# A change to a kernel

A Trainium2 kernel in raw Bass. Each change is traced through the code before it is run; then its result is given, and at the end why.

## The inputs

From the reference program:

~~~python
D_MODEL = 1024
BATCH = 1
SEQ = 512
DEPTH = 2
GRID_W = 64
CTX_LEN = 256
HEAD_DIM = 64
GROUP_W = D_MODEL // 4
A_HEADS = GROUP_W // HEAD_DIM
A_KV = A_HEADS // 2
B_HEADS = GROUP_W // HEAD_DIM
B_KV = B_HEADS // 2
F_CH = 64
F_GROUPS = GROUP_W // F_CH
R_HEADS = GROUP_W // HEAD_DIM
MIX_W = 4 * GROUP_W
Q_BLOCK = 128
WINDOW = 128
RET_CHUNK = 128
ROPE_THETA = 10000.0
FF_DIM = -(-8 * D_MODEL // (3 * 256)) * 256
ALPHA = (2.0 * DEPTH) ** 0.25
BETA = (8.0 * DEPTH) ** -0.25
NORM_EPS = 1e-6
NEG_INF = -1e30
F32 = jnp.float32
SPLITS = (A_HEADS * HEAD_DIM, A_KV * HEAD_DIM, A_KV * HEAD_DIM,
          B_HEADS * HEAD_DIM, B_KV * HEAD_DIM, B_KV * HEAD_DIM,
          F_GROUPS * F_CH,
          GROUP_W, GROUP_W, GROUP_W, GROUP_W)
SPLIT_IDX = tuple(int(i) for i in np.cumsum(SPLITS)[:-1])
IN_W = sum(SPLITS)
kernel_name = 'hybrid_parallel_group_dit_block'
_drawn_inputs = setup_inputs
def setup_inputs(seed: int = 0) -> dict:
    key = jax.random.key(seed)
    ks = jax.random.split(key, 20)
    D = D_MODEL
    def nrm(k, shape, s):
        return jax.random.normal(k, shape, F32) * s
    gamma0 = 1.0 - 2.0 ** (-5.0 - jnp.arange(R_HEADS, dtype=F32))
    decay_logit = jnp.log(gamma0 / (1.0 - gamma0))
    return {
        'x': nrm(ks[0], (BATCH, SEQ, D), 1.0),
        'c': nrm(ks[1], (BATCH, D), 1.0),
        'ctx': nrm(ks[2], (BATCH, CTX_LEN, D), 1.0),
        'c_ctx': nrm(ks[3], (D,), 1.0),
        'w_mod': nrm(ks[4], (DEPTH, D, 6 * D), 0.5 * D ** -0.5),
        'b_mod': nrm(ks[5], (DEPTH, 6 * D), 0.02),
        'w_in': nrm(ks[6], (DEPTH, D, IN_W), D ** -0.5),
        'a_q_norm': 1.0 + nrm(ks[7], (DEPTH, HEAD_DIM), 0.02),
        'a_k_norm': 1.0 + nrm(ks[8], (DEPTH, HEAD_DIM), 0.02),
        'b_sink': nrm(ks[9], (DEPTH, B_HEADS), 0.5),
        'f_mix': nrm(ks[10], (DEPTH, F_GROUPS, F_CH, F_CH), F_CH ** -0.5),
        'r_decay': decay_logit[None, None, :] + nrm(ks[11], (DEPTH, 2, R_HEADS), 0.05),
        'r_gn_w': 1.0 + nrm(ks[12], (DEPTH, GROUP_W), 0.02),
        'w_out': nrm(ks[13], (DEPTH, MIX_W, D), BETA * MIX_W ** -0.5),
        'ln1_w': 1.0 + nrm(ks[14], (DEPTH, D), 0.02),
        'ln1_b': nrm(ks[15], (DEPTH, D), 0.02),
        'w_gate_up': nrm(ks[16], (DEPTH, D, 2 * FF_DIM), D ** -0.5),
        'w_down': nrm(ks[17], (DEPTH, FF_DIM, D), BETA * FF_DIM ** -0.5),
        'ln2_w': 1.0 + nrm(ks[18], (DEPTH, D), 0.02),
        'ln2_b': nrm(ks[19], (DEPTH, D), 0.02),
    }
def setup_inputs(seed=0):
    import zlib
    import numpy as np
    out = dict(_drawn_inputs(seed))
    spreads = {}
    factors = {'ctx': 3.921,
     'c_ctx': 2.954,
     'b_mod': 5.306,
     'a_q_norm': 33.922,
     'a_k_norm': 29.09,
     'b_sink': 25.64,
     'r_gn_w': 51.831}
    for name, (base, spread) in spreads.items():
        noise = np.random.default_rng([zlib.crc32(name.encode()), seed]).standard_normal(out[name].shape)
        drawn = base * np.exp(spread * noise) if base else spread * noise
        out[name] = __import__('jax').numpy.asarray(drawn.astype(out[name].dtype))
    for name, factor in factors.items():
        out[name] = (out[name] * factor).astype(out[name].dtype)
    return out
~~~

## The kernel

This version passes the check below. Parts that the changes do not touch are left out, as marked.

~~~python
from contextlib import ExitStack
import numpy as np
import concourse.bass as bass
from concourse import mybir
ALU = mybir.AluOpType
ACT = mybir.ActivationFunctionType
F32 = mybir.dt.float32
R32 = mybir.dt.float32r
AX = mybir.AxisListType.X
P = 128
D = 1024
DEPTH = 2
CTX, SEQ = 256, 512
TOK = CTX + SEQ
NT = TOK // P
# ... lines 16 to 19 left out
HALF = FC // 2
KC = D // P
# ... lines 22 to 24 left out
NEG = -1e30
RING = 8
LAT = list(range(CT, NT))
ALL = list(range(NT))
SEGMENTS = {"win": [4] * 9, "modB": [0] * 8, "modG": [0] * 4, "wout": [4] * 4,
            "gu0": [4] * HALF, "dn0": [4, 4, 3] * 2, "gu1": [4] * HALF, "dn1": [4, 4, 3] * 2}
# ... lines 31 to 36 stand in the diff
        order.append((l, "win"))
        if l == 0:
# ... lines 39 to 53 stand in the diff
            (0, 1): [(1, "modA", 2), (1, "modA", 3)] + [(1, "modB", i) for i in range(4)]
                    + [(1, "modG", i) for i in range(2)],
            (1, 0): [(1, "modC", 0), (1, "modC", 1)], (1, 1): []}
def streams_of(item):
    return 2 if item[0] < DEPTH - 1 or item[1] == "modA" else 1
def ffn_plan():
    when, unit = {}, 0
    for half, items in FFN_MODS.items():
        total = sum(4 * 2 * streams_of(item) for item in items)
        spent, when[half] = 0, [[] for _ in range(HALF)]
        for n, item in enumerate(items):
            for part in range(4):
                when[half][spent * (HALF - 2) // total].append((unit, n, item, part))
# ... lines 67 to 69 left out
FFN_WHEN = ffn_plan()
# ... lines 71 to 102 left out
def build(nc, x, c, ctx_in, c_ctx, w_mod, b_mod, w_in, a_q_norm, a_k_norm, b_sink, f_mix, r_decay,
# ... lines 104 to 106 left out
    with stack:
        base = (nc.sbuf_base + 63) // 64 * 64
        at = [base]
        def place(name, shape, dt=F32, offset=None):
            size = int(np.prod(shape[1:])) * 4
            if offset is None:
                offset = at[0]
                at[0] += (size + 31) // 32 * 32
            return nc.alloc_sbuf_tensor_at(name, shape, dt, offset=offset)
        X = place("resid", [P, NT, D])
        act_hi = place("act_hi", [P, KC, TOK], R32)
        HI_END = at[0]
        act_lo = place("act_lo", [P, KC, TOK], R32)
# ... lines 120 to 123 left out
        stage = place("stage", [P, 2, 2048])
        ring_hi = place("ring_hi", [P, RING, 512], R32)
        ring_lo = place("ring_lo", [P, RING, 512], R32)
        PR = at[0]
# ... lines 128 to 130 left out
        qk_attn = {"A": place("qk_A", [P, 3, TOK], offset=PR), "B": place("qk_B", [P, 3, TOK], offset=PR + 12288)}
        v_attn = {"A": place("v_A", [P, NT, P], offset=PR + 9216), "B": place("v_B", [P, NT, P], offset=PR + 21504)}
        q_ret = place("q_ret", [P, 2, TOK], offset=PR + 24576)
        k_ret = place("k_ret", [P, 2, TOK], offset=PR + 30720)
        v_ret = place("v_ret", [P, NT, 256], offset=PR + 36864)
        gate_ret = place("gate_ret", [P, 2, TOK], offset=PR + 43008)
        u_four = place("u_four", [P, 2, TOK], offset=PR + 49152)
        post = place("post", [P, 2, 512], offset=PR + 55296)
        rope_grid = place("rope_grid", [P, 4, 2, HD], offset=PR + 60160)
        pre = place("pre", [P, NT, 512], offset=BR)
# ... lines 141 to 145 left out
        delta = place("delta", [P, 1152], offset=PR + 55296)
        ctx_part = place("ctx_part", [P, 640], offset=PR + 60160)
        strip = [place("strip0", [P, 2, 896], offset=PR + 12288), place("strip1", [P, 2, 896], offset=BR)]
        strip_ctx = [place("strip_ctx0", [P, 2, 640], offset=PR + 19456), place("strip_ctx1", [P, 2, 640], offset=BR + 7168)]
        decayed = place("decayed", [P, 2, 2, 512], offset=PR)
        dft_a = place("dft_a", [P, 3, 2, 512], offset=PR)
        four_ab = place("four_ab", [P, NT, 512], offset=HI_END - 12288)
        chan = place("chan", [P, 2, P], offset=LO_END - 2048)
        mix_bd = place("mix_bd", [P, 2, P], offset=LO_END - 1024)
        o_ret = place("o_ret", [P, 2, TOK], offset=PR + 49152)
        gn_sq = place("gn_sq", [P, TOK], offset=PR + 8192)
# ... lines 157 to 162 stand in the diff
        hs_lo = place("hs_lo", [P, 3, TOK], R32, offset=PR + 49152)
        xn = place("xn", [P, 2, D], offset=PR + 39936)
        hbuf = place("hbuf", [P, 2, D], offset=PR + 48128)
        bc = place("bc", [P, 4, D], offset=BR)
        mod_stage = place("mod_stage", [P, 2, 2, 512], offset=PR + 39936)
        mod_acc_ffn = place("mod_acc_ffn", [P, 3, 2, 512], offset=PR + 48128)
        ident_r = place("ident_r", [P, P], R32)
        ident = ident_r[:, :].bitcast(F32)
        rope_seq = place("rope_seq", [P, 4, 2, HD])
        mask_r = place("mask_r", [P, 2, P], R32)
# ... lines 173 to 175 left out
        st = place("st", [P, NT, 34])
        c_row = place("c_row", [2 * KC, P], offset=PR + 56320)
        b_rows = place("b_rows", [DEPTH * 48, P], offset=PR + 56832)
        xnT = place("xnT", [P, KC, TOK], offset=PR)
        mod_rows = place("mod_rows", [P, 2, 512], offset=PR + 48128)
        start_mod = [place(f"start_mod{i}", [P, 2048], offset=(PR + 24576, LO_END - 12288, BR, BR + 8192)[i]) for i in range(4)]
        b_col = place("b_col", [P, DEPTH * 48])
        ones = place("ones", [P, 1])
        c_silu = place("c_silu", [P, 2, KC])
        c_pairs = place("c_pairs", [P, 2 * KC + 32])
        pick_row = place("pick_row", [P, 2])
        mod_col = place("mod_col", [P, 4, KC, 2])
        ssq = place("ssq", [P, NT, 6])
        rms = place("rms", [P, NT, 6])
# ... lines 190 to 196 left out
        sink_r = place("sink_r", [P, 8], R32)
# ... lines 198 to 205 left out
        ps = stack.enter_context(nc.psum_tensor("ps", [P, 8, 512], F32))
        sems = {}
        def sem(*name):
            key = "_".join(str(n) for n in name)
            if key not in sems:
                sems[key] = stack.enter_context(nc.semaphore(key))
            return sems[key]
        c_in, const_in, ident_in = sem("c_in"), sem("const_in"), sem("ident_in")
        x_in = [sem("x_in", i) for i in range(NT)]
        start_mod_in = [sem("start_mod_in", i) for i in range(4)]
# ... lines 216 to 221 stand in the diff
        fill_read = sem("fill_read")
        ffn_mod_in = [sem("ffn_mod_in", 0), sem("ffn_mod_in", 1)]
        ffn_mod_used = sem("ffn_mod_used")
        c_ready = sem("c_ready")
        N_CONST = 4
        def tiles_of(l):
# ... lines 228 to 231 left out
            return [(0, 384), (384, 384)] if l < DEPTH - 1 else [(CTX, SEQ)]
        def kv_only(l, b, t):
            return l == DEPTH - 1 and b < 2 and t < CT
        def pre_count(l, b, n):
            return sum(len(block_tiles(l, a)) for a in range(b)) + n + 1
        def unit_wait(e, u):
# ... lines 238 to 244 stand in the diff
        COL_NO = {item: n for n, item in enumerate([(0, "modA", i) for i in START_BLOCKS] + [(0, "modB", i) for i in range(4)]
                                                   + [(1, "modA", i) for i in range(4)] + [(1, "modB", i) for i in range(4)])}
        def cols_done(l, seg):
            return max(COL_NO[(l, seg, i)] for i in range(4)) + 1
        def col_slots(item):
            l, seg, i = item
# ... lines 251 to 254 left out
        GATE_NO = {(l, seg, i): 4 * l + 2 * s + i for l in range(DEPTH) for s, seg in enumerate(("modG", "modC")) for i in range(2)}
# ... lines 256 to 264 left out
        def acc_wait(e, l, seg, p, n, nt, last_slot):
            if n == nt - 1:
                e.wait_ge(ring_used, last_slot + 1)
            else:
                need(e, seg + "_acc", l, p * (nt - 1) + n + 1)
        def win_last_slot(l, b):
            return SLOT0[(l, "win")] + (8 * b + 7 if b < 4 else 35)
# ... lines 272 to 288 left out
        def hid_slot(p, j):
# ... lines 290 to 293 left out
            return act_hi[:, s, :], act_lo[:, s, :]
        def hid_slot_wait(e, l, p, j):
            n, depth = (p % 2) * HALF + j, 3 if p < 2 else 8
            if n >= depth:
                m = n - depth
                e.wait_ge(ring_used, dn_slot(l, p - p % 2 + m // HALF, m % HALF) + 1)
            elif p >= 2:
                e.wait_ge(ring_used, SLOT0[(l, "gu1")] + 4 * (HALF - 1) + n // 2 + 1)
        def attn_pairs(l):
            pairs = []
            for g in "AB":
# ... lines 305 to 307 left out
                elif ctx:
# ... lines 309 to 311 left out
                for t, b in queries:
                    if t < CT:
                        keys = [0, 1]
                    elif g == "A":
                        keys = ALL
                    else:
                        keys = [0, 1] + [k for k in (t - 1, t, t + 1) if CT <= k < NT]
                    pairs.append((g, t, b, keys))
# ... lines 320 to 324 left out
        def chunks_to(l, i, which=(0, 1, 2)):
            return sum(c in which for pair in attn_pairs(l)[:i] for c in range(chunks(pair)))
        def attn_columns(l):
            return {4 * n + 6: item for n, item in enumerate(FILL[:4])} if l == 0 else {}
# ... lines 329 to 344 left out
        def ffn_sum_chunk(half, n):
            last = max(f for f in range(HALF) for _, m, _, part in FFN_WHEN[half][f] if m == n and part == 3)
# ... lines 347 to 360 left out
        def signals(name, l):
# ... lines 362 to 369 left out
            return {
                "win_acc": sum(blocks) - 4, "gate_silu": 2 * len(token_parts(l)), "wout_acc": 2 * (nt - 1), "dn_acc": 4 * (nt - 1),
                "pre_ready": sum(blocks), "post_ready": sum(blocks), "qk_T": sum(blocks),
                "qk_read": sum(blocks), "ssq_ready": NT, "squares": NT, "rms_sd": NT, "qkw_in": 32 if l == 0 else 48, "qkw_set": 1, "sink_set": 1,
# ... lines 374 to 382 left out
                "hid_hi": 4 * HALF, "hid_split": 4 * HALF, "wout_read": 2 * nt, "dn_read": 4 * nt,
            }[name]
        def need(e, name, l, n):
            before = NORMS[:NORMS.index(l)] if isinstance(l, tuple) else range(l)
            e.wait_ge(sem(name), n + sum(signals(name, k) for k in before))
        block = stack.enter_context(nc.Block())
        @block.sync
        def _(sp):
            def send(u, src):
                if u >= 2:
                    unit_release_wait(sp, u - 2)
                sp.dma_start(stage[:, u % 2, 0:src[1]].rearrange(src[2], **src[3]), src[0]).then_inc(unit_in[u % 2], 16)
# ... lines 395 to 397 left out
            def send_paired(u, w):
                unit_release_wait(sp, u - 2)
                src = w.rearrange("(g a b d) c -> a d g b c", g=2, a=2, b=2)
                for a in range(2):
                    for g in range(2):
                        dst = stage[a * HD:(a + 1) * HD, u % 2, g * 1024:(g + 1) * 1024].rearrange("p (b c) -> p b c", b=2)
# ... lines 404 to 419 left out
            sp.dma_start(c_row[0:KC, :], c[0].rearrange("(k p) -> k p", p=P)).then_inc(c_in, 16)
            sp.dma_start(c_row[KC:2 * KC, :], c_ctx.rearrange("(k p) -> k p", p=P)).then_inc(c_in, 16)
# ... lines 422 to 440 left out
            for l, seg in ORDER:
                u0 = UNIT0[(l, seg)]
# ... lines 443 to 446 left out
                    for i in range(2):
                        gate_bias(l + 1, "modG", i)
                if seg in MOD_BLOCKS:
                    for i, b in enumerate(MOD_BLOCKS[seg]):
                        if seg == "modG":
                            gate_bias(l, seg, i)
# ... lines 453 to 459 stand in the diff
                            send(u0 + i, rows(w_in[l], 0, 8, 2048, 256))
                elif seg == "wout":
                    for i in range(4):
                        if i % 2:
                            send(u0 + i, rows(w_out[l], 4, 4, (i // 2) * 512, 512))
                        else:
                            send_paired(u0 + i, w_out[l, 0:512, (i // 2) * 512:(i // 2 + 1) * 512])
                elif seg[:2] == "gu":
                    f0 = HALF * int(seg[2])
                    dst = [stage[:, q, :].rearrange("p (k g c) -> p k g c", k=KC, g=2) for q in range(2)]
                    def send_gu(e, f):
                        for h in range(2):
                            sp.dma_start(dst[(u0 + e) % 2][:, :, h, :], gu_src(l, h, f)).then_inc(unit_in[(u0 + e) % 2], 16)
                    for f in range(HALF):
                        unit_release_wait(sp, u0 + f - 2)
                        send_gu(f, f0 + f)
                else:
                    f0 = HALF * int(seg[2])
                    for i in range(6):
                        k0 = f0 + 4 * (i % 3)
                        send(u0 + i, rows(w_down[l], k0, SEGMENTS[seg][i], (i // 3) * 512, 512))
            for n, t in enumerate(LAT):
# ... lines 482 to 485 left out
        def _(pool):
            def split(g, par, j, n_hi):
                nc.gpsimd.tensor_scalar(ring_hi[:, g % RING, :], stage[:, par, j * 512:(j + 1) * 512], 1.0, 0.0,
                                        ALU.mult, ALU.add).then_inc(w_hi, 1)
                pool.wait_ge(w_hi, n_hi)
                nc.gpsimd.tensor_tensor(ring_lo[:, g % RING, :], stage[:, par, j * 512:(j + 1) * 512],
                                        ring_hi[:, g % RING, :].bitcast(F32), ALU.subtract).then_inc(w_ready, 1)
            def attention(l):
                for i, (g, t, b, keys) in enumerate(attn_pairs(l)):
                    need(pool, "den_ready", l, i + 1)
                    n = len(keys) * P
                    for a in range(2):
                        m = 2 * (i % 2) + a
                        nc.gpsimd.tensor_scalar(probs_slot(2 * i + a)[:, 0:n], probs_slot(2 * i + a)[:, 0:n], rden[:, m:m + 1], 0.0,
                                                ALU.mult, ALU.add).then_inc(sem("scaled"), 1)
            for l, seg in ORDER:
                u0, g0 = UNIT0[(l, seg)], SLOT0[(l, seg)]
                if seg == "wout":
# ... lines 504 to 511 stand in the diff
                        split(g0, u0 % 2, j, g0 + 1)
                        g0 += 1
                    u0 += 1
        @block.tensor
        def _(pe):
            def product(o, a_hi, a_lo, b_hi, b_lo, first, last):
                nc.tensor.matmul(o, a_hi, b_hi, start=first, stop=False)
                nc.tensor.matmul(o, a_hi, b_lo, start=False, stop=False)
                return nc.tensor.matmul(o, a_lo, b_hi, start=False, stop=last)
# ... lines 521 to 536 left out
            def start_transposes(n):
# ... lines 538 to 541 left out
                for k in range(KC):
# ... lines 543 to 552 left out
            def fill_rows(half):
# ... lines 554 to 556 left out
                for k in range(KC):
                    j = k % 4
                    mm = nc.tensor.matmul(ps[32 * j:32 * j + 32, 7, 256:512], c_pairs[:, 2 * k:2 * k + 32],
                                          stage[:, u % 2, k * 256:(k + 1) * 256], start=(k < 4), stop=(k >= 4),
# ... lines 561 to 586 left out
            def transposes(key, n):
# ... lines 588 to 593 left out
                for k in range(KC):
# ... lines 595 to 597 left out
            def project(l):
                g = SLOT0[(l, "win")]
# ... lines 600 to 606 left out
                    for k in range(2 if kv_only(l, b, t) else 0, nc_):
                        src = post[:, tp[0] % 2, k * P:(k + 1) * P]
                        mm = nc.tensor.transpose(ps[:, 6 + tp[0] % 2, k * P:(k + 1) * P], src, ident[:, :])
                    mm.then_inc(sem("qk_T"), 1)
                    tp[0] += 1
                if l > 0:
# ... lines 613 to 626 stand in the diff
                for b in range(1 if l else 0, 4):
                    tiles = block_tiles(l, b)
                    for j in range(8):
                        pe.wait_ge(w_ready, g + 1)
                        for n, t in enumerate(tiles):
                            if b == 0:
                                if n == 0:
                                    pe.wait_ge(sem("start_lo"), j + 1)
                            elif j == 0:
# ... lines 636 to 642 left out
                            mm = product(ps[:, t, w], act_hi[:, j, s], act_lo[:, j, s],
                                         ring_hi[:, g % RING, w], ring_lo[:, g % RING, w], j == 0, j == KC - 1)
                            if n == len(tiles) - 1:
                                mm.then_inc(ring_used, 1)
                            elif j == KC - 1:
                                mm.then_inc(sem("win_acc"), 1)
# ... lines 649 to 659 left out
                for j in range(4):
                    pe.wait_ge(w_ready, g + 1)
                    for q in range(2):
                        k = 2 * j + q
                        for c in range(2):
                            w = slice(q * 256 + c * P, q * 256 + (c + 1) * P)
                            for r, (c0, width) in enumerate(token_parts(l)):
# ... lines 667 to 669 left out
                                mm = product(ps[:, 2 * c + r, 0:width], ring_hi[:, g % RING, w], ring_lo[:, g % RING, w],
                                             act_hi[:, k, s], act_lo[:, k, s], k == 0, k == KC - 1)
                        if q:
                            mm.then_inc(ring_used, 1)
# ... lines 674 to 676 left out
            def attention(l):
# ... lines 678 to 683 left out
                def scores(i):
# ... lines 685 to 693 left out
                    for k in keys:
                        if runs and runs[-1][1] + runs[-1][2] == k and (col // 512 == runs[-1][0] // 512):
                            runs[-1][2] += 1
                        else:
                            runs.append([col, k, 1])
                        col += P
                    last = [None, None]
                    for c0, k0, m in runs:
# ... lines 702 to 707 left out
                        for a in range(2):
                            for j, (kk, which) in enumerate(masks):
# ... lines 710 to 728 left out
                def values(i):
# ... lines 730 to 741 left out
                    for j, k in enumerate(keys):
# ... lines 743 to 770 left out
            def fourier(l):
# ... lines 772 to 779 left out
                for n, t in enumerate(tiles):
# ... lines 781 to 820 left out
            def retention(l):
# ... lines 822 to 833 left out
                def values(i):
# ... lines 835 to 839 left out
                    for a in range(2):
                        h = 2 * c + a
                        mm = nc.tensor.matmul(ps[half[a], (4 if lat else 5) + 2 * c, 0:n], v_ret[:, s, h * HD:(h + 1) * HD],
                                              decayed[:, i % 2, a, 0:n], start=(s == 0), stop=(s == (NT if lat else CT) - 1),
# ... lines 844 to 854 left out
            def mix_out(l):
# ... lines 856 to 862 left out
                for j in range(8):
                    pe.wait_ge(w_ready, g + 1)
# ... lines 865 to 868 left out
                    for n, t in enumerate(tiles):
                        s = slice(t * P, (t + 1) * P)
                        mm = product(ps[:, t, :], act_hi[:, j, s], act_lo[:, j, s], ring_hi[:, g % RING, :],
                                     ring_lo[:, g % RING, :], j == 0, j == 7)
                        if n == nt - 1:
                            mm.then_inc(ring_used, 1)
                        elif j == 7:
# ... lines 876 to 879 left out
                    elif j == 2:
                        spread(l, 1)
                    elif j == 4:
                        need(pe, "gn_sd_ready", l, 2)
                        mod_gates(l, "modG", 6)
                last_pass(l, key, tiles, "wout", 1, g, 8, lambda j, s: (act_hi[:, j, s], act_lo[:, j, s]), None)
            def last_pass(l, key, tiles, seg, p, g, m, left, ready):
                nt = len(tiles)
                for n, t in enumerate(tiles):
# ... lines 889 to 891 left out
                    for j in range(8):
                        if n == 0:
                            pe.wait_ge(w_ready, g + j + 1)
# ... lines 895 to 897 left out
                        mm = product(ps[:, t, :], a_hi, a_lo, ring_hi[:, (g + j) % RING, :],
                                     ring_lo[:, (g + j) % RING, :], j == 0 and m == 8, j == 7)
                        if n == nt - 1:
                            mm.then_inc(ring_used, 1)
                        elif j == 7:
# ... lines 903 to 905 left out
            def gate_up(l, fh):
                lo_col, width, parts = (0, 384, 2) if l < DEPTH - 1 else (CTX, 512, 1)
                seg = f"gu{fh}"
                g0 = SLOT0[(l, seg)]
                f0 = fh * HALF
                def chunk(g, f):
                    if f >= 2:
                        need(pe, "hid_ready", l, f0 + f - 1)
                    elif f == 1:
                        need(pe, "dn_read", l, 2 * len(tiles_of(l)))
                    for n, item in enumerate(FFN_MODS[(l, fh)]):
# ... lines 917 to 919 left out
                    for j in range(4):
                        pe.wait_ge(w_ready, g + j + 1)
                        for q in range(2):
                            k = 2 * j + q
                            for gu in range(2):
                                w = slice(q * 256 + gu * P, q * 256 + (gu + 1) * P)
                                wh, wl = ring_hi[:, (g + j) % RING, w], ring_lo[:, (g + j) % RING, w]
                                for r in range(parts):
# ... lines 928 to 932 left out
                                    mm = product(o, wh, wl, act_hi[:, k, s], act_lo[:, k, s], k == 0, k == 7)
                        mm.then_inc(ring_used, 1)
                def part(f, r, last):
                    for gu in range(2):
                        o, s = part_place(l, f, gu, r)
                        for j in range(4):
                            g = g0 + 4 * f + j
                            pe.wait_ge(w_ready, g + 1)
                            for k in (2 * j, 2 * j + 1):
                                w = slice(k % 2 * 256 + gu * P, k % 2 * 256 + (gu + 1) * P)
                                mm = product(o, ring_hi[:, g % RING, w], ring_lo[:, g % RING, w], act_hi[:, k, s], act_lo[:, k, s],
                                             k == 0, k == 7)
                            if last and gu:
                                mm.then_inc(ring_used, 1)
                if fh == 0:
# ... lines 948 to 953 left out
                    for f, r in steps:
# ... lines 955 to 957 left out
                        part(f, r, r == n_parts - 1)
# ... lines 959 to 962 left out
                for f in range(0 if fh else 2, HALF):
                    chunk(g0 + 4 * f, f)
            def down(l, fh):
# ... lines 966 to 968 left out
                def sums():
                    for n, item in enumerate(FFN_MODS[(l, fh)]):
# ... lines 971 to 973 left out
                def piece(p, j, t):
# ... lines 975 to 977 left out
                    return product(ps[:, t, :], a_hi[:, s], a_lo[:, s], ring_hi[:, g % RING, :], ring_lo[:, g % RING, :],
                                   j == 0, j == HALF - 1)
                def arrived(p, j):
                    pe.wait_ge(w_ready, seg_slot[p] + j + 1)
                    need(pe, "hid_split", l, p * HALF + j + 1)
                for dh in range(2):
                    p = 2 * fh + dh
                    by_tile = 0 if dh == 0 else 3 if fh else 2
                    if dh == 0:
# ... lines 987 to 992 left out
                        if not late:
                            mm.then_inc(ring_used, 1)
# ... lines 995 to 998 left out
                        if late:
                            mm.then_inc(ring_used, 1)
                    else:
                        for n, t in enumerate(tiles):
                            need(pe, "dn_read", l, (p - 1) * nt + n + 1)
                            for j in range(by_tile):
# ... lines 1005 to 1007 left out
                                if n == nt - 1:
                                    mm.then_inc(ring_used, 1)
                    for j in range(max(by_tile, 1), 3 if p == 3 else HALF):
# ... lines 1011 to 1014 left out
                        for n, t in enumerate(tiles):
                            mm = piece(p, j, t)
                            if n == nt - 1:
                                mm.then_inc(ring_used, 1)
                            elif j == HALF - 1:
                                mm.then_inc(sem("dn_acc"), 1)
                    if p == 3:
                        last_pass(l, (l, 2), tiles, "dn", 3, dn_slot(l, 3, 3), 11,
                                  lambda j, s: tuple(h[:, s] for h in hid_slot(3, 3 + j)),
                                  lambda j: need(pe, "hid_split", l, 3 * HALF + 3 + j + 1))
            pe.wait_ge(sem("start_set"), 1)
            pe.wait_ge(sem("c_row_ready"), 1)
            nc.tensor.transpose(ps[:, 2, 0:2 * KC], c_row[:, :], ident[0:2 * KC, 0:2 * KC]).then_inc(sem("c_T"), 1)
# ... lines 1028 to 1035 left out
            for n in range(3, NT):
# ... lines 1037 to 1039 left out
            for l in range(DEPTH):
# ... lines 1041 to 1043 left out
                need(pe, "pre_ready", l, pre_count(l, 3, NT - 1))
# ... lines 1045 to 1055 left out
        def _(act):
# ... lines 1057 to 1063 left out
            def mod_gates(l, seg, bank):
                for i, b in enumerate(MOD_BLOCKS[seg]):
# ... lines 1066 to 1070 left out
            def norm_steps(key, tiles):
# ... lines 1072 to 1076 left out
                for step in range(nt + 2):
                    for s, n in ((3, step - 2), (4, step - 2), (2, step - 1), (5, step - 2), (1, step)):
# ... lines 1079 to 1085 left out
                        elif s == 2 and not last:
                            need(act, "var2", key, n + 1)
                            a.activation(st[:, t, 31:32], st[:, t, 30:31], ACT.Sqrt, bias=eps[:, :]).then_inc(sem("sd2"), 1)
                        elif s == 3 and not last:
# ... lines 1090 to 1094 left out
                        elif s == 4 and not last:
# ... lines 1096 to 1098 left out
                            for k in range(4 if shared_modulation(key, n) else 0, KC):
# ... lines 1100 to 1103 left out
                        elif s == 5 and not last:
# ... lines 1105 to 1107 left out
                            a.activation(act_hi[:, :, t * P:(t + 1) * P], hbuf[:, n % 2, :].rearrange("p (k t) -> p k t", k=KC),
                                         ACT.Copy).then_inc(sem("h_hi"), 1)
            def project(l):
                tp = [0]
                def read_T(b, n, t):
# ... lines 1113 to 1117 left out
                    elif b == 0:
                        ins = a.activation(qk_attn["A"][:, :, s], src[:, 0:3, :], ACT.Copy)
                    elif b == 1:
                        a.activation(qk_attn["B"][:, 0:2, s], src[:, 0:2, :], ACT.Copy)
                        ins = a.activation(qk_attn["B"][:, 2:3, s], src[:, 2:3, :], ACT.Copy, scale=0.125)
                    elif b == 2:
# ... lines 1124 to 1129 left out
                for b in range(4):
                    if 0 < b < 4:
                        if b == 1:
                            for n, t in enumerate(ALL):
                                need(act, "ssq_ready", l, n + 1)
                                h0 = 4 if kv_only(l, 0, t) else 0
                                a.activation(rms[:, t, h0:], ssq[:, t, h0:], ACT.Sqrt, bias=eps[:, :], scale=1.0 / HD).then_inc(sem("rms_sd"), 1)
                        for n, t in enumerate(block_tiles(l, b - 1)):
# ... lines 1138 to 1144 stand in the diff
                        if 0 < b < 4:
                            need(act, "post_ready", l, pre_count(l, b - 1, len(block_tiles(l, b - 1)) - 1))
                        acc = ps[:, t, :]
                        if b < 2:
                            a.activation(v_attn["AB"[b]][:, t, :], acc[:, 384:512], ACT.Copy)
                            w = slice(256 if kv_only(l, b, t) else 0, 384)
                            ins = a.activation(pre[:, t, w], acc[:, w], ACT.Copy)
                        elif b == 2:
# ... lines 1153 to 1157 left out
                    if b == 0:
                        for n, t in enumerate(tiles):
# ... lines 1160 to 1164 left out
                for n, t in enumerate(block_tiles(l, 3)):
# ... lines 1166 to 1168 left out
                act.wait_ge(ring_used, win_last_slot(l, 4) + 1)
                for r, (c0, width) in enumerate(token_parts(l)):
                    for c in range(2):
                        a.activation(gate_ret[:, c, c0:c0 + width], ps[:, 2 * c + r, 0:width], ACT.Silu).then_inc(sem("gate_silu"), 1)
            def attention(l):
                pairs = attn_pairs(l)
                total = len(pairs)
                def probabilities(i, a_head):
# ... lines 1177 to 1184 left out
                    elif i >= 2:
# ... lines 1186 to 1199 left out
                def out_hi(i):
# ... lines 1201 to 1207 left out
                    a.activation(act_hi[:, 2 * "AB".index(g) + b, t * P:(t + 1) * P], ps[:, 7, 0:P], ACT.Copy).then_inc(sem("o_hi"), 1)
# ... lines 1209 to 1239 left out
            def fourier(l):
# ... lines 1241 to 1246 left out
                for n, t in enumerate(tiles):
# ... lines 1248 to 1265 left out
                for n in range(4 if need_ctx else 2):
                    ch = n % 2
                    if need_ctx and n < 2:
                        a.activation(act_hi[:, 4 + ch, 0:CTX], ps[:, 5, ch * 256:(ch + 1) * 256], ACT.Copy).then_inc(sem("four_hi"), 1)
                    else:
                        a.activation(act_hi[:, 4 + ch, CTX:TOK], ps[:, 6 + ch, :], ACT.Copy).then_inc(sem("four_hi"), 1)
            def group_norm(l):
# ... lines 1273 to 1294 left out
                def out_hi(c):
                    need(act, "y_ready", l, c + 1)
                    a.activation(act_hi[:, 6 + c, live], gn_x[:, live], ACT.Copy).then_inc(sem("y_hi"), 1)
# ... lines 1298 to 1320 left out
            def gate_half(l, fh):
                width, parts = (384, 2) if l < DEPTH - 1 else (512, 1)
                lo_col = 0 if l < DEPTH - 1 else CTX
                g0 = SLOT0[(l, f"gu{fh}")]
                def chunk(f, done, free):
                    e = f % 2
                    act.wait_ge(ring_used, done)
# ... lines 1328 to 1332 left out
                units = [(f, *unit) for f in range(HALF) for unit in FFN_WHEN[(l, fh)][f]]
                def load_mods(done):
                    for n, (_, u, _, (ml, seg, i), part) in enumerate(units):
                        if (units[n - 2][0] if n >= 2 else -1) != done:
# ... lines 1337 to 1340 left out
                        src = w_mod[ml, part * 2 * P:(part * 2 + 2) * P, b * 512:(b + 1) * 512]
                        act.dma_start(mod_stage[:, u % 2, :, :], src.rearrange("(k p) c -> p k c", p=P)).then_inc(ffn_mod_in[u % 2], 16)
                if fh == 1:
                    act.wait_ge(ring_used, g0)
                load_mods(-1)
                for f in range(HALF):
# ... lines 1347 to 1351 left out
                    chunk(f, g0 + 4 * f + 4, fh * HALF + f - 1 if f >= 2 else None)
# ... lines 1353 to 1359 left out
            for n, t in enumerate(LAT):
# ... lines 1361 to 1365 left out
            a.activation(c_pairs[:, 0:2 * KC].rearrange("p (k s) -> p k s", s=2), ps[:, 2, 0:2 * KC].rearrange("p (s k) -> p k s", s=2),
                         ACT.Copy)
            a.activation(c_silu[:, :, :], ps[:, 2, 0:2 * KC].rearrange("p (s k) -> p s k", s=2), ACT.Copy).then_inc(c_ready, 1)
# ... lines 1369 to 1373 left out
            def modulate(k):
# ... lines 1375 to 1379 left out
                a.activation(act_hi[:, k, :], xnT[:, k, :], ACT.Copy).then_inc(sem("start_hi"), 1)
            act.wait_ge(sem("start_set"), 1)
            for step in range(NT + 2):
                for n in (step, step - 1, step - 2):
                    if not 0 <= n < NT:
# ... lines 1385 to 1389 left out
                    elif n == step - 1:
# ... lines 1391 to 1402 left out
            act.wait_ge(sem("start_raw_a"), NT)
            act.wait_ge(sem("start_raw_d"), NT)
# ... lines 1405 to 1410 left out
            for k in range(4, KC):
# ... lines 1412 to 1417 left out
            for l in range(DEPTH):
# ... lines 1419 to 1422 left out
                need(act, "post_ready", l, pre_count(l, 3, NT - 1))
# ... lines 1424 to 1443 left out
        def _(dve):
# ... lines 1445 to 1455 left out
            def low(dst, src, high):
                return v.tensor_tensor(dst, src, high.bitcast(F32), ALU.subtract)
            def residual(l, seg, p, n, t, nt, last_slot, half, fresh):
# ... lines 1459 to 1463 left out
                link(v.tensor_tensor(y, y, bc[:, 0 if t >= CT else 1, cols], ALU.mult))
                if fresh:
                    ins = v.scalar_tensor_tensor(X[:, t, cols], X[:, t, cols], ALPHA, y, ALU.mult, ALU.add)
                else:
                    ins = v.tensor_tensor(X[:, t, cols], X[:, t, cols], y, ALU.add)
# ... lines 1469 to 1473 left out
            def norm_steps(key, tiles, first):
# ... lines 1475 to 1478 left out
                def low_part(n):
                    if not last and 0 <= n < len(tiles):
                        need(dve, "h_hi", key, n + 1)
                        c = slice(tiles[n] * P, (tiles[n] + 1) * P)
                        done(low(act_lo[:, :, c], hbuf[:, n % 2, :].rearrange("p (k t) -> p k t", k=KC), act_hi[:, :, c]), "low_ready")
                def modulate_half(n):
# ... lines 1485 to 1490 left out
                    for k in range(4):
                        ins = v.tensor_scalar(hbuf[:, n % 2, k * P:(k + 1) * P], ps[:, 6, k * P:(k + 1) * P],
                                              mod_col[:, 2 * which + 1, k, stream:stream + 1],
                                              mod_col[:, 2 * which, k, stream:stream + 1], ALU.mult, ALU.add)
                    done(ins, "h_half")
                for step in range(len(tiles) + 3):
                    for s in (2, 1, 0):
# ... lines 1498 to 1507 left out
                        elif s == 1:
                            if first:
# ... lines 1510 to 1513 left out
                                link(v.scalar_tensor_tensor(X[:, t, :], X[:, t, :], st[:, t, 12:13], bc[:, 2, :],
                                                            ALU.subtract, ALU.mult))
# ... lines 1516 to 1539 left out
            def project(l):
# ... lines 1541 to 1545 left out
                def rotate(dst, src, heads, grid, t):
                    table = (rope_grid if grid else rope_seq)[:, t - CT, :, :]
                    s3 = src.rearrange("p (h d) -> p h d", d=HD)
                    axes, part = (2, 16) if grid else (1, 32)
# ... lines 1550 to 1646 left out
            def attention(l):
# ... lines 1648 to 1668 left out
                def out_low(i):
# ... lines 1670 to 1672 left out
                    low(act_lo[:, ch, c], ps[:, 7, 0:P], act_hi[:, ch, c]).then_inc(sem("o_lo"), 1)
                dve.wait_ge(ring_used, win_last_slot(l, 4) + 1)
# ... lines 1675 to 1718 left out
            def retention(l):
# ... lines 1720 to 1722 left out
                def decays(i):
# ... lines 1724 to 1727 left out
                    for a in range(2):
# ... lines 1729 to 1734 left out
                        v.tensor_tensor(decayed[:, i % 2, a, 0:n], ps[:, 2 * (i % 2) + a, 0:n], d,
                                        ALU.mult).then_inc(sem("decayed_ready"), 1)
# ... lines 1737 to 1880 left out
def kernel(**inputs):
# ... lines 1882 to 1887 left out
    for name in _INS:
        a = _np.ascontiguousarray(inputs[name])
        arrays[f"in_{name}_dram"] = a
        args.append(nc.dram_tensor(f"in_{name}_dram", a.shape, _mybir.dt.from_np(a.dtype), kind="ExternalInput").ap())
    for i, (shape, dtype) in enumerate(_OUTS):
        dt = _mybir.dt.from_np(_np.dtype(dtype))
        args.append(nc.dram_tensor(f"out_{i}_dram", shape, dt, kind="ExternalOutput").ap())
# ... lines 1895 to 1898 left out
~~~

## The check

Each version is built for the chip and then run in the instruction-level simulator with its race detector on. The run must end, and the outputs must be finite and agree with the reference within bounds. A version can fail by a data race, a semaphore race, a deadlock, NaN or inf, wrong values, a read of memory that it has not written, or a refusal by the build. The simulator fills memory that was never written with NaN and refuses most reads of bytes that still belong to an earlier tile.

## Change 1, to the kernel above

~~~diff
--- before.py
+++ after.py
@@ -31,6 +31,8 @@
 MOD_BLOCKS = {"modA": [0, 1, 2, 3], "modB": [6, 7, 8, 9], "modG": [4, 5], "modC": [10, 11]}
 START_BLOCKS = [0, 2, 1, 3]
 START_TILES = LAT + list(range(CT))
+def segment(key):
+    return [-4] * 2 + [4] * 7 if key == (1, "win") else SEGMENTS[key[1]]
 def plan():
     order = []
     for l in range(DEPTH):
@@ -39,15 +41,16 @@
             order += [(l, "modB"), (l, "modG")]
         order += [(l, s) for s in ("wout", "gu0", "dn0", "gu1", "dn1")]
     unit0, slot0, units = {}, {}, []
-    slots = mods = 0
+    slots = mods = own = 0
     sent = [0, 0]
     for key in order:
-        unit0[key], slot0[key] = len(units), slots
-        for i, n in enumerate(SEGMENTS[key[1]]):
-            slots += n
+        unit0[key], slot0[key] = len(units), slots - (8 if key == (1, "win") else 0)
+        for i, n in enumerate(segment(key)):
+            slots += max(n, 0)
             mods += n == 0
+            own += max(-n, 0)
             sent[len(units) % 2] += 4 if key[1] == "wout" and i % 2 == 0 else 2 if key[1][:2] == "gu" else 1
-            units.append((key, n, slots, mods, sent[len(units) % 2]))
+            units.append((key, n, own if n < 0 else slots, mods, sent[len(units) % 2]))
     return order, unit0, slot0, units
 ORDER, UNIT0, SLOT0, UNITS = plan()
 FFN_MODS = {(0, 0): [(1, "modA", 0), (0, "modC", 0), (1, "modA", 1), (0, "modC", 1)],
@@ -157,6 +160,9 @@
         gn_sd = place("gn_sd", [P, TOK], offset=PR + 55296)
         gn_x = place("gn_x", [P, TOK], offset=BR + 12288)
         centre = place("centre", [P, 2, P], offset=BR + 15360)
+        own_at = [PR + 12288 + 4096 * e for e in range(6)] + [PR, PR + 4096]
+        own_hi = [place(f"own_hi{e}", [P, 512], R32, offset=own_at[e]) for e in range(8)]
+        own_lo = [place(f"own_lo{e}", [P, 512], R32, offset=own_at[e] + 2048) for e in range(8)]
         hid = place("hid", [P, HALF, TOK], offset=PR)
         silu_g = place("silu_g", [P, 2, TOK], offset=PR + 33792)
         hs_hi = place("hs_hi", [P, 3, TOK], R32, offset=PR + 39936)
@@ -216,6 +222,7 @@
         unit_in = [sem("unit_in", 0), sem("unit_in", 1)]
         bias_row_in = [sem("bias_row_in", 0), sem("bias_row_in", 1)]
         w_hi, w_ready, ring_used, mod_used = sem("w_hi"), sem("w_ready"), sem("ring_used"), sem("mod_used")
+        own_hi_ready, own_ready = sem("own_hi_ready"), sem("own_ready")
         col_out, col_read = sem("col_out"), sem("col_read")
         gate_summed, gate_row_ready, gate_out, gate_read = (sem("gate_summed"), sem("gate_row_ready"), sem("gate_out"),
                                                             sem("gate_read"))
@@ -238,7 +245,9 @@
             e.wait_ge(unit_in[u % 2], 16 * UNITS[u][4])
         def unit_release_wait(e, u):
             _, n, slots, mods, _ = UNITS[u]
-            if n:
+            if n < 0:
+                e.wait_ge(own_ready, slots)
+            elif n:
                 e.wait_ge(w_ready, slots)
             else:
                 e.wait_ge(mod_used, mods)
@@ -453,7 +462,7 @@
                         for h in range(2):
                             send(u0 + 2 * i + h, rows(w_mod[l], 0, 8, b * 512 + h * 256, 256))
                 elif seg == "win":
-                    for i in range(0 if l else 2, len(SEGMENTS[seg])):
+                    for i in range(0 if l else 2, len(segment((l, seg)))):
                         if i < 8:
                             send(u0 + i, rows(w_in[l], 4 * (i % 2), 4, (i // 2) * 512, 512))
                         else:
@@ -504,8 +513,16 @@
                     attention(l)
                 if seg in MOD_BLOCKS:
                     continue
-                for n in SEGMENTS[seg]:
+                for i, n in enumerate(segment((l, seg))):
                     unit_wait(pool, u0)
+                    if n < 0:
+                        need(pool, "hid_split", l - 1, 4 * HALF)
+                        for j in range(-n):
+                            e, part = 4 * i + j, stage[:, u0 % 2, j * 512:(j + 1) * 512]
+                            nc.gpsimd.tensor_scalar(own_hi[e][:, :], part, 1.0, 0.0, ALU.mult, ALU.add).then_inc(own_hi_ready, 1)
+                            pool.wait_ge(own_hi_ready, e + 1)
+                            nc.gpsimd.tensor_tensor(own_lo[e][:, :], part, own_hi[e][:, :].bitcast(F32),
+                                                    ALU.subtract).then_inc(own_ready, 1)
                     for j in range(n):
                         if g0 >= RING:
                             pool.wait_ge(ring_used, g0 - 7)
@@ -613,14 +630,12 @@
                     for n, t in enumerate(ALL):
                         wait_low(pe, key, n)
                         for j in range(8):
-                            pe.wait_ge(w_ready, g + j + 1)
+                            pe.wait_ge(own_ready, j + 1)
                             s, w = slice(t * P, (t + 1) * P), slice(256 if kv_only(l, 0, t) else 0, 512)
-                            mm = product(ps[:, t, w], act_hi[:, j, s], act_lo[:, j, s],
-                                         ring_hi[:, (g + j) % RING, w], ring_lo[:, (g + j) % RING, w], j == 0, j == KC - 1)
-                            if n == NT - 1:
-                                mm.then_inc(ring_used, 1)
-                            elif j == KC - 1:
-                                mm.then_inc(sem("win_acc"), 1)
+                            mm = product(ps[:, t, w], act_hi[:, j, s], act_lo[:, j, s], own_hi[j][:, w], own_lo[j][:, w],
+                                         j == 0, j == KC - 1)
+                            if j == KC - 1:
+                                mm.then_inc(sem("own_used") if n == NT - 1 else sem("win_acc"), 1)
                             if (n, j) in ((0, 4), (0, 7), (2, 4)):
                                 transposes(key, {(0, 4): 3, (0, 7): 4, (2, 4): 5}[n, j])
                     g += 8
@@ -1138,7 +1153,9 @@
                             read_T(b - 1, n, t)
                     tiles = block_tiles(l, b)
                     for n, t in enumerate(tiles):
-                        if n == len(tiles) - 1:
+                        if n == len(tiles) - 1 and b == 0 and l > 0:
+                            act.wait_ge(sem("own_used"), 1)
+                        elif n == len(tiles) - 1:
                             act.wait_ge(ring_used, win_last_slot(l, b) + 1)
                         else:
                             need(act, "win_acc", l, sum(len(block_tiles(l, q)) - 1 for q in range(b)) + n + 1)
~~~

### Trace

1. The hunks, in order.
   - `segment(key)`: for `(1, "win")` gives `[-4] * 2 + [4] * 7`, otherwise `SEGMENTS`.
   - `plan()`: an `own` counter; `slot0` of `(1, "win")` lowered by 8; the stored count of a negative unit is `own`.
   - `own_hi`, `own_lo`: eight pairs of [P, 512] R32 buffers at PR and above.
   - Semaphores `own_hi_ready`, `own_ready`, and `own_used` by name.
   - `unit_release_wait`: a negative branch on `own_ready`.
   - SP: the length of the win loop.
   - Pool: a branch for negative units, after a wait on `hid_split`.
   - PE `project`: block 0 of layer 1 reads `own_*`, increments `own_used` once, no longer increments `ring_used`.
   - ACT: the last tile of block 0 waits on `own_used`.

2. Plan arithmetic. Call S the number of ring slots planned before `(1, "win")`. `slot0` is S - 8. Two units add `max(-4, 0)` = 0 to `slots` and bring `own` to 4 and 8. Seven units add 28, so the segment ends at S + 28. The next segment, wout, starts at S + 28, which equals the number of splits that Pool will have done. The `sent` counter still rises by one per unit. This agrees with SP, where the loop length is 9 as before.

3. PE counts. `g = SLOT0[(1, "win")]` = S - 8; block 0 uses `own_*`; then `g += 8` gives S. Blocks 1 to 3 wait for `w_ready` at S + 1 up to S + 24, and the four gate slots run to S + 28. `w_ready` stands at S when this starts. `ring_used` rises by 24 and 4, which gives S + 28. `win_last_slot(1, 1)` is S - 8 + 15 = S + 7, so ACT waits for S + 8, the end of block 1. `win_last_slot(1, 4) + 1` is S + 28. These agree.

4. Space of the own buffers. Each pair takes 4096 bytes. Pairs 0 to 5 cover PR + 12288 to PR + 36864; pairs 6 and 7 cover PR to PR + 8192. `hid` covers PR to PR + 33792 (11 x 3072), and `silu_g` runs to PR + 39936. `xn`, `mod_stage`, `hs_hi` start at PR + 39936, above every own buffer. No memory is added, since all have offsets.

5. Does an own write meet a live reader of `hid`? Pool waits `need(pool, "hid_split", l - 1, 4 * HALF)`, 44 for layer 0, which is the whole count of that signal. `need(pe, "hid_split", l, p * HALF + j + 1)` shows it rises once per chunk in each of four passes, so the 44th follows the last subtraction that reads `hid`. The hid-writing lines that read `silu_g` are left out, but every chunk of `hid` must exist before its split. That closes it for the printed lines.

6. Does a layer 1 write land on an own buffer before PE has read it? `v_A` lies at PR + 9216 to PR + 12288, the gap between own 7 and own 0, so ACT's copies in block 0 miss them. `qk_A` at PR is written by `read_T(0, ...)` in the b = 1 pass, after ACT's `own_used` wait in the b = 0 loop. `qk_B`, `v_B`, `q_ret`, `k_ret` come later still. PE completes matmuls in program order, so one increment on the last one covers all earlier reads. Closed by `act.wait_ge(sem("own_used"), 1)`.

7. Pool's own branch, run by hand. Unit 0: j = 0..3, e = 0..3; `own_hi_ready` waits 1..4, and `own_ready` reaches 4. Unit 1: e = 4..7, counts to 8. SP's release waits 4 and 8. PE waits `own_ready` at j + 1. Each subtraction waits for its own high part. All exact.

8. Pool's ring part of the same loop. The line `u0, g0 = UNIT0[(l, seg)], SLOT0[(l, seg)]` gives g0 = S - 8. For a negative unit `for j in range(n)` is `range(-4)`, empty, and the own branch has no `g0 += 1`; only `u0 += 1` follows. Does anything move g0 to S before unit 2? The printed loop is complete from `for i, n` to `u0 += 1`, and nothing does. PE has `g += 8`; Pool has no counterpart.

9. Unit 2, first trip, therefore runs with g0 = S - 8. The slot index is unchanged, since (S - 8) % 8 = S % 8. The waits are not:
   - `pool.wait_ge(ring_used, g0 - 7)` asks for S - 15, where slot S needs S - 7.
   - `split(g0, ..., g0 + 1)` asks `w_hi` >= S - 7, while `w_hi` already stands at S.

   Middle trip, g0 = S + 4 (the 13th): `ring_used` >= S - 3, where S + 5 is needed. Last trip, g0 = S + 19, the 28th slot: S + 12, where S + 20 is needed. Every one of the 28 trips is short by 8, a full turn of the ring.

10. What then stands between the first split and the old reader? The ring position S % 8 last held slot S - 8, the first of the eight slots of layer 0's final `last_pass` in `dn1`. There `mm.then_inc(ring_used, 1)` comes only at `n == nt - 1`, so all eight slots are read by each of six tiles until the end. `ring_used` >= S - 15 says only that slots up to S - 16 are free. Pool's other waits here are `hid_split` at 44, which is needed before the final chunk's first product, the unit's DMA, and `own_hi_ready`, which counts Pool's own high parts. None follows PE's last read. So Pool's `ring_hi` write is unordered with PE's reads of slot S - 8. Later slots are in the same state: slot S + 8 may overwrite slot S, held by block 1, with no wait for it.

11. The second wait, alone: the subtraction reads `ring_hi` and follows the `tensor_scalar` that writes it. With `w_hi` already at S, the wait for S - 7 passes at once, so no semaphore orders the pair. The Trainium skill's GPSIMD page says completion gates what waits on the semaphore and does not hold back the next Pool instruction; it reports stale bytes for partitions of different cores. Here each core reads its own partitions, so by that page's measurement this is the weaker of the two, though the wait no longer covers it. Step 10 stands without it.

12. Would the run stop earlier? The waits are too low rather than too high, so nothing hangs from them; `w_ready` and `ring_used` totals still match. New operands are SBUF tensors of a form already used by `split`, so the build has nothing to object to.

13. Forecast: layer 1's win ring splits overwrite slots that PE is still allowed to read, because Pool's g0 lags by eight. The missing order holds on every schedule; wrong sums would be a consequence and come after. A race detector should report the ring access first, as a data race.

Verdict before the run: it fails with a data race (chance of passing: 3 in 100).

### Result

The version failed with a data race.

~~~text
RaceCondition: Single-core race (core 0)
WRITE(ring_hi_56) without proper synchronization with prior op READ(ring_hi_56) which is PE instruction #4925, but this WRITE is only synchronized with PE instructions through #4850.
Prior Instruction I-7820 :  PE Matmult out=[dt.float32@ps_set+1536:[[4096, 128], [1, 512]]] in=[dt.float32r@ring_hi_56_set:[[4096, 128], [1, 512]], dt.float32r@act_lo_51_set+4992:[[6144, 128], [1, 128]]] start_tensor_calc=False stop_tensor_calc=False tile_size=(128, 128) tile_position=(0, 0) 
Current Instruction I-1346 :  PL TensorScalarPtr wait:S[ring_used]>=169 out=[dt.float32r@ring_hi_56_set:[[4096, 128], [1, 512]]] in=[dt.float32@stage_55_set+2048:[[4096, 128], [1, 512]], 1, 0] op0=AluOpType.mult reverse0=False op1=AluOpType.add reverse1=False apply_transpose=False is_tensor_scalar_addr=False is_scalar_tensor_tensor=False is_tensor_tensor_scan=False negate_second_output=False  update:S[w_hi]++1
~~~

## Trying a fix

Steps 8 to 10 found it. S is 184, so Pool's g0 enters unit 2 as 176 and 176 - 7 gives the message's `ring_used` >= 169. The write hits `ring_hi` position 0 under PE #4925, while order reaches only #4850. Pool must count the eight own splits too.

~~~diff
--- before.py
+++ after.py
@@ -524,4 +524,5 @@
                             nc.gpsimd.tensor_tensor(own_lo[e][:, :], part, own_hi[e][:, :].bitcast(F32),
                                                     ALU.subtract).then_inc(own_ready, 1)
+                            g0 += 1
                     for j in range(n):
                         if g0 >= RING:
~~~

Eight own splits bring g0 from 176 to 184, so the first ring split waits for `ring_used` >= 177 and its subtraction for `w_hi` >= 185; the last ends at 212, where wout starts. PE can reach 177 without layer 1 weights, so no cycle appears. No memory or signal is added. The remaining risk is a left-out reader of the own buffers' bytes, or a left-out wait that still counts block 0 in `ring_used`. Chance of passing: 84 in 100.

The patched version passed the check.

The patched version passed, which confirms that Pool's count was the fault. It cures it: each own split moves g0 on by one, and no wait is added beyond the slot's own. It was not run on a chip. Nothing of the change is given up, though ring splits again wait for PE's last reads. The feared readers in left-out lines did not show. Starting Pool's g0 eight higher for `(1, "win")` would serve too, untested.

## Why change 1 failed

The rule is the ring's own: a split into slot g may start only when `ring_used` has reached g - 7, the increment after the last product that reads slot g - 8. Before the change each of block 0's eight splits took a ring slot and did `g0 += 1`, so index and data agreed. The overview page of the Trainium skill says that engines synchronize only through semaphores, so a chip may also multiply by overwritten weights.

The trace in hindsight. The forecast was right. Step 8 decided it, by finding that nothing printed moves Pool's g0, and steps 9 and 10 gave the arithmetic and the overwritten slot; all three hold. The result bears out step 10: the `hid_split` wait does not cover PE's last reads. Step 5 rested in part on left-out lines. Step 11's weaker point, the `w_hi` wait already met, is not in the message; in the patched version that wait is for 185 and counts its own high part.

To carry over. When a change takes some units out of a shared ring but keeps a lowered start index, check that every engine's own copy of that index, here Pool's g0 beside PE's g, advances past the removed units before the next reuse wait.
